# A change to a kernel

A Trainium2 kernel in raw Bass. Each change is traced through the code before it is run; then its result is given, and at the end why.

## The inputs

From the reference program:

~~~python
D_MODEL = 1024
BATCH = 1
SEQ = 512
DEPTH = 2
CTX_LEN = 256
GRID_W = 64
HEAD_DIM = 64
A_HEADS = 8
A_KV_HEADS = 2
A_WINDOW = 128
A_BLOCK = 128
B_HEADS = 8
NA_ROWS = 8
NA_COLS = 16
C_CH = 512
C_KSIZE = 31
M_HEADS = 4
M_DIM = 128
M_CHUNK = 128
N_BRANCH = 4
BRANCH_W = 512
N_EXPERTS = 16
EXPERT_FF = 1024
CAPACITY_FACTOR = 2
ROPE_BASE = 10000.0
LN_EPS = 1e-6
NEG_INF = -1e30
PROJ_SIZES = (A_HEADS * HEAD_DIM, A_KV_HEADS * HEAD_DIM, A_KV_HEADS * HEAD_DIM,
              B_HEADS * HEAD_DIM, B_HEADS * HEAD_DIM, B_HEADS * HEAD_DIM,
              2 * C_CH,
              M_HEADS * M_DIM, M_HEADS * M_DIM, M_HEADS * M_DIM, M_HEADS * M_DIM, 4 * M_HEADS)
PROJ_W = sum(PROJ_SIZES)
kernel_name = 'hybrid_dit_parallel_mixers_ec_moe'
_drawn_inputs = setup_inputs
def setup_inputs(seed: int = 0) -> dict:
    key = jax.random.key(seed)
    ks = jax.random.split(key, 40)
    f32 = jnp.float32
    D = D_MODEL
    beta = (8.0 * DEPTH) ** -0.25
    nrm = lambda k, shape, s: jax.random.normal(k, shape, f32) * s
    f_bias = jnp.linspace(3.0, 6.0, M_HEADS, dtype=f32)[None, :]
    mlstm_gate_b = jnp.concatenate([nrm(ks[10], (DEPTH, M_HEADS), 0.1), f_bias + nrm(ks[11], (DEPTH, M_HEADS), 0.1),
                                    nrm(ks[12], (DEPTH, M_HEADS), 0.1), f_bias + nrm(ks[13], (DEPTH, M_HEADS), 0.1)], axis=-1)
    return {
        'x': nrm(ks[0], (BATCH, SEQ, D), 1.0),
        'c': nrm(ks[1], (BATCH, D), 1.0),
        'ctx': nrm(ks[2], (BATCH, CTX_LEN, D), 1.0),
        'c_ctx': nrm(ks[3], (D,), 1.0),
        'w_mod': nrm(ks[4], (DEPTH, D, 6 * D), 0.5 * D ** -0.5),
        'b_mod': nrm(ks[5], (DEPTH, 6 * D), 0.02),
        'w_in': nrm(ks[6], (DEPTH, D, PROJ_W), D ** -0.5),
        'attn_sink': nrm(ks[7], (DEPTH, A_HEADS), 0.5),
        'na_rpb': nrm(ks[8], (DEPTH, B_HEADS, 2 * NA_ROWS - 1, 2 * NA_COLS - 1), 0.1),
        'conv_w': nrm(ks[9], (DEPTH, C_KSIZE, C_CH), C_KSIZE ** -0.5),
        'conv_b': nrm(ks[14], (DEPTH, C_CH), 0.02),
        'conv_ln_g': 1.0 + nrm(ks[15], (DEPTH, C_CH), 0.02),
        'conv_ln_b': nrm(ks[16], (DEPTH, C_CH), 0.02),
        'mlstm_gate_b': mlstm_gate_b,
        'w_branch': nrm(ks[17], (DEPTH, N_BRANCH, BRANCH_W, D), beta * BRANCH_W ** -0.5),
        'w_gate': nrm(ks[18], (DEPTH, D, N_BRANCH * D), D ** -0.5),
        'b_gate': nrm(ks[19], (DEPTH, N_BRANCH * D), 0.02),
        'w_out': nrm(ks[20], (DEPTH, D, D), beta * D ** -0.5),
        'ln1_g': 1.0 + nrm(ks[21], (DEPTH, D), 0.02),
        'ln1_b': nrm(ks[22], (DEPTH, D), 0.02),
        'w_router': nrm(ks[23], (DEPTH, D, N_EXPERTS), D ** -0.5),
        'w_exp_gate': nrm(ks[24], (DEPTH, N_EXPERTS, D, EXPERT_FF), D ** -0.5),
        'w_exp_up': nrm(ks[25], (DEPTH, N_EXPERTS, D, EXPERT_FF), D ** -0.5),
        'w_exp_down': nrm(ks[26], (DEPTH, N_EXPERTS, EXPERT_FF, D), beta * EXPERT_FF ** -0.5),
        'ln2_g': 1.0 + nrm(ks[27], (DEPTH, D), 0.02),
        'ln2_b': nrm(ks[28], (DEPTH, D), 0.02),
    }
def setup_inputs(seed=0):
    import zlib
    import numpy as np
    out = dict(_drawn_inputs(seed))
    spreads = {}
    factors = {'attn_sink': 64.0,
     'na_rpb': 64.0,
     'conv_b': 8.0,
     'conv_ln_g': 24.61,
     'conv_ln_b': 24.16,
     'b_gate': 8.0}
    for name, (base, spread) in spreads.items():
        noise = np.random.default_rng([zlib.crc32(name.encode()), seed]).standard_normal(out[name].shape)
        drawn = base * np.exp(spread * noise) if base else spread * noise
        out[name] = __import__('jax').numpy.asarray(drawn.astype(out[name].dtype))
    for name, factor in factors.items():
        out[name] = (out[name] * factor).astype(out[name].dtype)
    return out
~~~

## The kernel

This version passes the check below. Parts that the changes do not touch are left out, as marked.

~~~python
import concourse.bass as bass
from concourse import mybir
from contextlib import ExitStack, contextmanager
import numpy as np
P = 128
D = 1024
KD = D // P
DEPTH = 2
LAT, CTX = 512, 256
TOK = LAT + CTX
TL, TC = LAT // P, CTX // P
NT = TL + TC
# ... lines 13 to 16 left out
MU = 2 * MH
KS = 31
HALO = KS // 2
BW = 512
FB = BW // P
NBR = 4
E = 16
CAPL, CAPC = 2 * LAT // E, 2 * CTX // E
CAP = CAPL + CAPC
# ... lines 26 to 30 left out
RING = 4
TLAG, OLAG = 2, 3
NPROB, NSOFT, NTURN = 3, 5, 3
WB = 2048
QC = WB // KD
NCH = 512
# ... lines 37 to 39 left out
MV = P + 1
MOD_BLOCKS = 6 * D // QC
MOD_FIRST = 8
IN_BLOCKS = 22
EXP_BLOCKS = 12
MIX_SPLITS = IN_BLOCKS + 2 * 2 * NBR
# ... lines 46 to 53 stand in the diff
S_CONV, S_AB, S_D, S_O, S_MERGE = 0, 4, 14, 20, 22
ROPE_AT = (12, 15, 17, 19, 25, 28)
def expert_block(b):
# ... lines 57 to 61 left out
    before = sum(g < b for g in G_SPLITS)
# ... lines 63 to 69 left out
def ring_plan(l):
    def pair(g, i):
        return [("mod", layer, 2 * p + b) for layer, p in MOD_GROUPS[g][i:i + 1] for b in range(2)] if l == 0 else []
    plan = [("mod", 0, b) for b in range(MOD_FIRST)] + pair(0, 0) + pair(0, 1) if l == 0 else []
    for q in range(IN_BLOCKS):
        if q in MOD_AB:
            plan += pair(*MOD_AB[q])
        if q in MOD_D:
            plan += pair(*MOD_D[q])
# ... lines 79 to 90 stand in the diff
B_EXP = [FIRST[l] + len(PLAN[l]) for l in range(DEPTH)]
ORD = [{key: FIRST[l] + i for i, key in enumerate(PLAN[l])} for l in range(DEPTH)]
def split_block(l, q):
# ... lines 94 to 96 left out
a_max rows1_in router_in slots slots_out rows2_in acc_zero put_zero e_put e_val pair_in xg x2 x_out mod_cols modb_in mod_moved mod_stored modt_in mod_turned h_tmp h_hi h_done xhat_T
conv_glu rope_done rope_rot conv_sum conv_sq conv_sumsq a_exp a_scores a_probT a_turned a_out a_values m_cum
m_u m_uT m_cm m_cmT m_nM m_args m_rows m_scores m_arg m_keys m_weights m_wrow m_qh m_num m_mm m_kw m_state m_outer o_sig o_mm o_gated o_out
o_turned z_part p_y xn xn_hi xn_lo h2_tmp xn_T r_logits r_aff r_affT r_slotT g_out g_mm e_acc e_hid e_turned e_hH e_hL
# ... lines 101 to 103 left out
""".split()
# ... lines 105 to 111 left out
def outs_before(l, i):
    return sum(outs for _, _, _, outs in half_steps(l)[:i])
# ... lines 114 to 127 left out
class Chain:
    def __init__(self, eng, sem):
        self.eng, self.sem, self.n, self.at = eng, sem, 0, None
# ... lines 131 to 133 left out
    def wait(self, lag=0):
        self.eng.wait_ge(self.sem, self.n - lag if self.at is None else self.at + self.n - lag)
# ... lines 136 to 138 left out
        self.sem, self.before, self.now = sem, 0, 0
# ... lines 140 to 142 left out
    def at(self, v):
        return self.sem, v + self.before
    def next_layer(self):
        self.before, self.now = self.before + self.now, 0
# ... lines 147 to 152 left out
class Parts:
# ... lines 154 to 160 left out
    def by(self, b, j):
        return (self.ring_used, 1) if self.place[b, j] is None else self.early.by(1)
    def of(self, b, j):
        n = self.place[b, j]
        return (self.ring_used, b + 1) if n is None else self.early.at(n)
def build(nc, A, out):
# ... lines 167 to 171 left out
    with ctx:
# ... lines 173 to 178 left out
        def S(name, l=None):
            assert (name in LAYER_SIGNALS) == (l is not None), name
            return sems[name]
        mod_d = nc.dram_tensor("mod_d", (DEPTH, 2, 6 * D), f32, kind="Internal").ap()
        x_d = nc.dram_tensor("x_d", (NT, P, D), f32, kind="Internal").ap()
# ... lines 184 to 189 left out
        hx = ctx.enter_context(nc.sbuf_tensor("hx", [P, 2 * KD * TOK], f32r))
        area = sb("area", [P, AREA])
        consts = sb("consts", [P, 4 * P + 3 * P])
        s2T = sb("s2T", [P, KD, 2])
# ... lines 194 to 199 left out
        ps = ctx.enter_context(nc.psum_tensor("ps", [P, 8, 512], f32))
# ... lines 201 to 205 left out
        def cut(t, at, *shape):
            n = int(np.prod(shape))
            assert at + n <= t.shape[1], (at, n, t.shape)
            v = t[:, at:at + n]
            if len(shape) == 2:
                v = v.rearrange("p (a b) -> p a b", a=shape[0])
            if len(shape) == 3:
                v = v.rearrange("p (a b c) -> p a b c", a=shape[0], b=shape[1])
            return v, at + n
# ... lines 215 to 217 left out
        ys, work = area[:, 0:NBR * FB * TOK], area[:, NBR * FB * TOK:AREA]
        WORK = AREA - NBR * FB * TOK
        h_hi, h_lo, _ = parts_of(hx, 0, KD, TOK)
        xn_hi, xn_lo, _ = parts_of(hx, 0, NT, D)
        y_v = [cut(ys, i * FB * TOK, FB, TOK)[0] for i in range(NBR)]
        mod_row, o = cut(work, 0, MOD_FIRST * QC)
# ... lines 224 to 232 stand in the diff
                if runs and runs[-1][0] == layer:
                    runs[-1][3] += 1
                else:
# ... lines 236 to 238 left out
        xhat, _ = cut(ys, o, NT, D)
        htmp, _ = cut(work, 0, 2, KD, P)
# ... lines 241 to 244 left out
        vB, _ = cut(ys, 2 * FB * TOK, NT, BW)
# ... lines 246 to 259 left out
        hD, _ = cut(ys, 0, NT, BW)
# ... lines 261 to 266 left out
        lf_c, _ = cut(mcols, o2, NT, MU)
# ... lines 268 to 277 left out
        m_row, _ = cut(work, oD, 3, P)
        sig_o, _ = cut(work, oG, 2, QC)
        zT, _ = cut(work, WORK - KD * TOK, KD, TOK)
# ... lines 281 to 287 left out
        h2t, _ = cut(work, 0, 2, KD, P)
        wr, _ = cut(work, 2 * D, KD, E)
# ... lines 290 to 299 left out
        xgT, _ = cut(ys, 0, KD, E, CAP)
        acc, o = cut(work, 0, NT, D)
        pair, o = cut(work, o, 2, TOK)
# ... lines 303 to 315 left out
        rows2, _ = cut(ys, NT * D, 4, D)
# ... lines 317 to 347 left out
        class Split:
# ... lines 349 to 353 left out
            def mixers_to(self, l, end):
                key = "split" + self.which
                for q in range(state.get((key, l), 0), min(end, MIX_SPLITS)):
                    n = split_block(l, q)
                    if self.which == "hi":
                        self.eng.wait_ge(ring_in[n % RING], 16 * (n // RING + 1))
                        if q >= 2:
                            self.eng.wait_ge(ring_used, split_block(l, q - 2) + 1)
                        nc.scalar.activation(part[:, q % 2, 0, :], raw[:, n % RING, :], ACT.Copy).then_inc(S("split_h"), 1)
                    else:
                        self.eng.wait_ge(S("split_h"), l * (MIX_SPLITS + EXP_BLOCKS * E) + q + 1)
                        self.tt.tensor_tensor(part[:, q % 2, 1, :], raw[:, n % RING, :],
                                              part[:, q % 2, 0, :].bitcast(f32), ALU.subtract).then_inc(S("split_p"), 1)
                    state[key, l] = q + 1
# ... lines 368 to 376 left out
        def layer(l):
            @block.sync
            def _(sp):
# ... lines 380 to 391 left out
                def load(src, k, cols):
                    nonlocal n
                    slot_free(n)
                    dst = raw[:, n % RING, :]
                    if k:
                        dst = dst.rearrange("p (k n) -> p k n", k=k)
                        src = src[:, cols:cols + WB // k].rearrange("(k p) n -> p k n", p=P)
                    sp.dma_start(dst, src).then_inc(ring_in[n % RING], 16)
# ... lines 400 to 416 left out
                with sp.Fori(0, E // 2) as i:
                    for j in range(2 * EXP_BLOCKS):
# ... lines 419 to 424 left out
                        src = A[name][l, bass.ds(i * 2 + j // EXP_BLOCKS, 1), kh * NCH:(kh + 1) * NCH, c:c + NCH]
                        sp.dma_start(raw[:, (n0 + j) % RING, :].rearrange("p (k n) -> p k n", k=4),
                                     src.rearrange("a (k p) n -> p (a k) n", p=P)).then_inc(ring_in[(n0 + j) % RING], 16)
# ... lines 428 to 430 left out
            def _(pool):
                st = state.setdefault("pool", Stages(pool))
                load = nc.gpsimd.dma_start
                split = Split(pool, "lo")
# ... lines 435 to 438 left out
                for dst, name in ((consts[:, :], "consts"), (s2T[:, :, :], "cT"), (iotas[:, :], "iotas"))[:3 if l == 0 else 0]:
                    load(dst, A[name]).then_inc(S("const_in"), 16)
                full = tiles_out(l)
                def load_mod_bias(g):
                    if g:
                        pool.wait_ge(*S("mod_moved", 0).at(g))
                    for layer, p, i, n in mod_runs(g):
                        src = A["b_mod"][layer:layer + 1, 4 * P * p:4 * P * (p + n)].rearrange("o (q c n) -> c o q n", q=n, c=4)
                        for c in range(4):
                            load(mod_tiles(g)[32 * c:32 * c + 2, 1, i * P:(i + n) * P].rearrange("s (q n) -> s q n", q=n),
                                 src[c].to_broadcast([2, n, P])).then_inc(*S("modb_in", 0).by(16))
                def store_mod(g):
                    pool.wait_ge(*S("mod_moved", 0).at(g + 1))
                    for layer, p, i, n in mod_runs(g):
                        dst = mod_d[layer, :, 4 * P * p:4 * P * (p + n)].rearrange("s (q c n) -> c s q n", q=n, c=4)
                        for c in range(4):
                            load(dst[c], mod_tiles(g)[32 * c:32 * c + 2, 0, i * P:(i + n) * P].rearrange("s (q n) -> s q n", q=n)
                                 ).then_inc(*S("mod_stored", 0).by(16))
# ... lines 457 to 480 left out
                if l == 0:
                    load_mod_bias(0)
                nc.gpsimd.memset(cpad, 0.0).then_inc(*S("conv_zero", l).by(1))
                if l == 0:
                    store_mod(0)
                split.mixers_to(l, 1)
                st.leave()
                split.mixers_to(l, 2)
                if l == 0:
                    stored(0)
                    load_mod_bias(1)
# ... lines 492 to 494 left out
                if l == 0:
                    store_mod(1)
                    load_mod_bias(2)
                    store_mod(2)
                pool.wait_ge(*S("conv_tapped", l).at(1))
                load(yc_d[:, :, 0:full * P], yc[:, :, 0:full * P]).then_inc(*S("yc_out", l).by(16))
                split.mixers_from(l, S_D)
                split.mixers_to(l, S_D + 1)
# ... lines 503 to 505 left out
                def load_bias(i):
                    _, hh, n = head_pairs(l)[withbias[i]]
# ... lines 508 to 510 left out
                for i in range(len(withbias)):
                    if i == 2:
                        split.mixers_to(l, S_D + 2)
# ... lines 514 to 519 left out
                if l == 0:
                    load_mod_bias(3)
                split.mixers_to(l, S_O)
                if l == 0:
                    store_mod(3)
                split.mixers_to(l, S_O + 1)
# ... lines 526 to 529 left out
                split.mixers_to(l, S_O + 2)
# ... lines 531 to 535 left out
                                                ALU.mult).then_inc(*S("m_qh", l).by(1))
                st.leave()
                if l == 0:
                    load_modt(0, 2, 4)
# ... lines 540 to 546 stand in the diff
                    load(rows1[:, v, :], src.to_broadcast([P, D])).then_inc(*S("rows1_in", l).by(16))
                load(wr, A["w_router"][l].rearrange("(k p) e -> p k e", p=P)).then_inc(*S("router_in", l).by(16))
                for t in range(full + 1):
                    if t < full:
# ... lines 551 to 554 left out
                        pool.wait_ge(*S("xn", l).at(t))
                        load(x1_d[t - 1], xt[:, (t - 1) % 2, :]).then_inc(*S("x1_out", l).by(16))
                pool.wait_ge(*S("x1_out", l).at(16 * full))
# ... lines 558 to 572 stand in the diff
                h0 = l * (MIX_SPLITS + EXP_BLOCKS * E) + MIX_SPLITS
                with turns(pool, E // 2) as i:
                    for j in range(2):
                        e = i * 2 + j
                        pool.wait_ge(ring_used, i * 2 * EXP_BLOCKS + (B_EXP[l] + EXP_BLOCKS * j - 4))
                        src = xgT[:, :, bass.ds(e, 1), :].rearrange("p k a c -> p k (a c)")
                        nc.gpsimd.tensor_copy(xg_hi, src).then_inc(*S("xg", l).by(1))
                        pool.drain()
                        nc.gpsimd.tensor_tensor(xg_lo, src, xg_hi.bitcast(f32), ALU.subtract
                                                ).then_inc(*S("xg", l).by(1))
                        pool.wait_ge(*S("e_put", l).at(i * 2 + j + 1))
                        for v in range(2):
                            load(pair[0:CAPL, v, 0:LAT], slot_d[l, v, bass.ds(e, 1), 0:LAT].to_broadcast([CAPL, LAT])
                                 ).then_inc(*S("pair_in", l).by(16))
                            if full == NT:
                                load(pair[CAPL:CAP, v, LAT:TOK],
# ... lines 589 to 596 left out
                for v, src in enumerate((mod_d[l, 0:1, 5 * D:6 * D], mod_d[l, 1:2, 5 * D:6 * D],
                                         A["ln2_g"][l:l + 1, :], A["ln2_b"][l:l + 1, :])):
                    load(rows2[:, v, :], src.to_broadcast([P, D])).then_inc(*S("rows2_in", l).by(16))
# ... lines 600 to 602 left out
                for t in range(full):
                    pool.wait_ge(*S("x2", l).at(t + 1))
                    dst = x_d[t] if l < DEPTH - 1 else out[0, t * P:(t + 1) * P, :]
                    load(dst, x2v[:, t, :]).then_inc(*S("x_out", l).by(16))
# ... lines 607 to 610 left out
            def _(pe):
                st = state.setdefault("pe", Stages(pe))
                mm = nc.tensor.matmul
# ... lines 614 to 629 left out
                def passes(dst, pairs):
                    for i, (a, b) in enumerate(pairs):
                        last = mm(dst, a, b, start=i == 0, stop=i == len(pairs) - 1)
                    return last
                def feature_major(bank, w, c, toks):
                    for a, b, bk in toks:
                        last = passes(ps[:, bank + bk, 0:b - a],
# ... lines 637 to 639 left out
                def token_major(dst, w, c0, c1, t):
                    return passes(dst, [(h[:, k, t * P:(t + 1) * P], w[u][:, k, c0:c1]) for k in range(KD)
                                        for h, u in ((h_hi, 0), (h_hi, 1), (h_lo, 0))])
                full = tiles_out(l)
                even = [(0, TOK // 2, 0), (TOK // 2, TOK, 1)]
# ... lines 645 to 655 stand in the diff
                def turn_modt(rows):
                    pe.wait_ge(*S("modt_in", l).at(2 * rows))
                    nc.tensor.transpose(ps[:, 4, 0:rows], modt[0:rows, :], ident[0:rows, 0:rows]
                                        ).then_inc(*S("mod_turned", l).by(1))
                if l == 0:
                    for c in range(MOD_FIRST):
                        w = take()
                        passes(psf[0:2, c * QC:(c + 1) * QC], [(s2T[:, k, :], w[:, k, :]) for k in range(KD)]).then_inc(ring_used, 1)
# ... lines 664 to 673 left out
                for t in range(NT):
# ... lines 675 to 680 left out
                    if l == 0 and t < 2:
                        mod_pair(0, t)
# ... lines 683 to 693 left out
                def project(name, groups, done, depth, between={}, ahead={}):
                    pa = group_parts(name, l, groups)
                    block, w = None, None
                    for g, (b, j, _, kind, what, _) in enumerate(groups):
# ... lines 698 to 705 left out
                        bank = 2 * (g % depth)
                        if kind == "f":
                            last = feature_major(bank, w, j * P, some if what[0] == "q" else even)
                        else:
                            last = token_major(ps[:, bank, 0:P + 4 * MH] if what == "vA" else ps[:, bank, 0:QC],
                                               w, 0, P + 4 * MH if what == "vA" else QC, j)
                        last.then_inc(*pa.by(ORD[l]["in", b], j))
                def rope(j):
# ... lines 714 to 718 left out
                    src = y_v[0][:, j, 0:LAT] if j < FB else kA[:, j - FB, 0:LAT]
                    mm(ps[:, 6, :], rot, src, start=True, stop=True).then_inc(*S("rope_rot", l).by(1))
                project("ab_part", AB_GROUPS, S("ab_out", l), 3,
                        {0: lambda: pe.wait_ge(*S("conv_glu", l).at(3)), 2: lambda: pe.wait_ge(*S("conv_glu", l).at(4)),
                         **{ROPE_AT[j]: lambda j=j: rope(j) for j in range(6)}},
                        {} if l else {b: lambda at=at: mod_pair(*at) for b, at in MOD_AB.items()})
                st.leave()
                us, gs = head_pairs(l), turn_groups(l)
                def values(w):
                    u, b0, nb = gs[w]
                    kind, hh, t = us[u]
                    tiles = key_tiles(kind, t)
                    pe.wait_ge(*S("a_probT", l).at(w + 1))
                    if b0 == 0 and u >= 2:
                        pe.wait_ge(*S("a_out", l).at(u - 1))
                    for b in range(b0, b0 + nb):
                        for h2 in range(2):
                            c = hh // 2 * HD if kind == "A" else (2 * hh + h2) * HD
                            v = (vA if kind == "A" else vB)[:, tiles[b], c:c + HD]
                            last = mm(ps[h2 * HD:(h2 + 1) * HD, 6 + u % 2, 0:P], v,
                                      probT[:, w % NTURN, (2 * (b - b0) + h2) * P:(2 * (b - b0) + h2 + 1) * P],
                                      start=b == 0, stop=b == len(tiles) - 1)
                    last.then_inc(*S("a_values", l).by(1))
# ... lines 742 to 793 left out
                mm(ps[:, 1, 0:NT * MU], ones, lf_c[:, :, :], start=True, stop=True).then_inc(*S("m_cum", l).by(1))
# ... lines 795 to 800 left out
                mm(ps[:, 3, 2 * nr:3 * nr], ones[0:nr, :], m_row[0:nr, 2, 0:nr], start=True, stop=True).then_inc(*S("m_cmT", l).by(1))
# ... lines 802 to 804 left out
                def front(i):
                    j, d, ch, outs = hs[i]
                    c, io = slice(ch * P, (ch + 1) * P), outs_before(l, i)
                    if outs:
# ... lines 809 to 817 left out
                        for q in range(MH):
                            last = mm(ps[:, 2 + io % 2, q * P:(q + 1) * P], kD[:, q, c], y_v[3][:, q, c], start=True, stop=True)
# ... lines 820 to 827 left out
                for i, (j, d, ch, outs) in enumerate(hs):
                    if i + 1 < len(hs):
                        front(i + 1)
                    if outs:
# ... lines 832 to 838 left out
                        for q in range(MH):
                            dst = ps[:, 4 + q // 2, q % 2 * MV:(q % 2 + 1) * MV]
                            last = mm(dst, m_pt[:, io % 2, q, :], vD[:, ch, q, :], start=True, stop=j == 0)
                            if j:
                                last = mm(dst, m_qw[:, io % 2, q, :], cst[:, d * MH + q, :], start=False, stop=True)
                        last.then_inc(*S("m_mm", l).by(1))
                    if i < last_state:
# ... lines 846 to 848 left out
                        for q in range(MH):
                            last = mm(ps[:, 6 + q // 2, q % 2 * MV:(q % 2 + 1) * MV], m_kt[:, i % 2, q, :], vD[:, ch, q, :],
# ... lines 851 to 878 left out
                for it in range(2 * NBR):
                    i = BRANCHES[it % NBR]
                    if it == NBR - 1:
                        pe.wait_ge(*S("ya_in", l).at(16))
                    wb = None
                    for j in range(FB):
                        if j % 2 == 0:
                            wg = take_split()
                        if g >= 2:
                            pe.wait_ge(*S("z_part", l).at(g - 1))
                        feature_major(4 * (g % 2), wg, j % 2 * P, some).then_inc(*pa.by(*gate_part(l, it, j)))
                        if wb is None:
                            m_ = ORD[l]["branch", it]
                            pe.wait_ge(ring_in[m_ % RING], 16 * (m_ // RING + 1))
                            wb = raw[:, m_ % RING, :].rearrange("p (k n) -> p k n", k=FB)
                        for a, b, bk in some:
                            last = passes(ps[:, 4 * (g % 2) + 2 + bk, 0:b - a],
                                          [(wb[:, k, j * P:(j + 1) * P], y_v[i][:, k, a:b]) for k in range(FB)])
# ... lines 897 to 902 stand in the diff
                for t in range(full + 2):
                    if t < full:
                        if t >= 2:
# ... lines 906 to 918 left out
                    if t >= 2:
                        pe.wait_ge(*S("h2_tmp", l).at(t - 1))
                        if t == 2:
                            pe.wait_ge(*S("router_in", l).at(16))
                        passes(ps[:, 6, (t - 2) * E:(t - 1) * E], [(h2t[:, t % 2, k, :], wr[:, k, :]) for k in range(KD)]
# ... lines 924 to 940 stand in the diff
                last.then_inc(*S("r_slotT", l).by(1))
                st.leave()
                g = 0
# ... lines 944 to 969 left out
                with turns(pe, E // 2) as i:
                    for j in range(2):
                        pe.wait_ge(*S("xg", l).at(i * 4 + 2 * j + 2))
                        for b in range(EXP_BLOCKS):
# ... lines 974 to 980 left out
                            if b < 8:
                                bank, (x_hi, x_lo) = b // 2, (xg_hi, xg_lo)
                            else:
                                bank, (x_hi, x_lo) = 5 + b % 2, (hd_hi, hd_lo)
# ... lines 985 to 988 left out
                            for a, (x, y) in enumerate(pairs):
                                last = mm(ps[0:CAP, bank, :], x, y, start=kh == 0 and a == 0, stop=kh == 1 and a == len(pairs) - 1)
# ... lines 991 to 1007 left out
            def _(act):
# ... lines 1009 to 1011 left out
                split = Split(act, "hi")
                if l == 0:
                    act.wait_ge(S("const_in"), 48)
                    fn(s2T[:, :, :], s2T[:, :, :], ACT.Silu).then_inc(S("silu"), 1)
# ... lines 1016 to 1052 left out
                def copies(name, groups, done, depth, between={}):
                    pa = group_parts(name, l, groups)
                    for g, (b, j, count, _, what, idx) in enumerate(groups):
# ... lines 1056 to 1060 left out
                        bank = 2 * (g % depth)
# ... lines 1062 to 1071 left out
                        else:
                            dst = {"qA": y_v[0], "kA": kA, "qB": y_v[1], "kB": kB, "qD": y_v[3], "kD": kD}[what]
# ... lines 1074 to 1174 left out
                for it in range(2 * NBR):
                    for j in range(FB):
                        act.wait_ge(*pa.of(*gate_part(l, it, j)))
                        if g >= 2:
                            act.wait_ge(*S("z_part", l).at(g - 1))
                        col = it // NBR * FB + j
                        bank, bcol = 4 * (g % 2), mgate_b[:, BRANCHES[it % NBR], col:col + 1]
# ... lines 1182 to 1208 left out
                for k in range(KD):
                    for grp in range(3 if ctx_out else 2):
                        act.wait_ge(*S("g_mm", l).at(g + 1))
                        s = grp // 2
                        dst = xgT[:, k, 8 * grp:8 * grp + 8, 0:CAPL] if grp < 2 else xgT[:, k, :, CAPL:CAP]
# ... lines 1214 to 1221 left out
                def hi(i, s):
                    act.wait_ge(ring_in[(r0 + s) % RING], i * (16 * body // RING) + 16 * ((r0 + s) // RING + 1))
                    act.wait_ge(ring_used, i * body + (r0 + s - 2))
                    src = raw[:, (r0 + s) % RING, :].rearrange("p (k n) -> p k n", k=4)
                    fn(expert_part(s, 0), src, ACT.Copy).then_inc(S("split_h"), 1)
# ... lines 1227 to 1261 left out
            def _(dve):
# ... lines 1263 to 1272 left out
                def result(bank, v):
                    if ctx_out:
                        return ps[:, bank:bank + 2, 0:TOK // 2], even(v)
                    return ps[:, bank, :], v[:, 0:LAT]
                def standardise(src, dst, sf, var, std, count):
                    for half in range(2):
                        own(V.bn_stats(sf[:, 6 * half:6 * half + 6], src[:, half * 512:(half + 1) * 512]))
# ... lines 1280 to 1282 left out
                    V.tensor_scalar(sf[:, 14:15], sf[:, 13:14], EPS, None, ALU.add).then_inc(*var.by(1))
# ... lines 1284 to 1286 left out
                    return V.tensor_scalar(dst, src, sf[:, 12:13], sf[:, 16:17], ALU.subtract, ALU.mult)
# ... lines 1288 to 1292 left out
                    own(standardise(xall[:, t, :], xhat[:, t, :], stat[:, t % 2, :], S("var", l), S("std", l), t + 1))
                def move_mod(g):
                    banks = mod_tiles(g)
                    dve.wait_ge(ring_used, max(ORD[0]["mod", layer, 2 * p + 1] for layer, p in MOD_GROUPS[g]) + 1)
# ... lines 1297 to 1306 stand in the diff
                    for v in range(v0, v1):
                        V.tensor_scalar(modc[:, v, :, :].rearrange("p k s -> p s k"),
                                        ps[:, 4, (v - v0) * 2 * KD:(v - v0 + 1) * 2 * KD].rearrange("p (s k) -> p s k", s=2),
                                        float(v % 2), None, ALU.add)
                if l == 0:
                    dve.wait_ge(*S("mod_bias", l).at(16))
                    for c in range(0, MOD_FIRST, 2):
                        dve.wait_ge(ring_used, c + 2)
                        V.tensor_tensor(mod_row[0:2, c * QC:(c + 2) * QC], psf[0:2, c * QC:(c + 2) * QC],
                                        mod_bias[0:2, c * QC:(c + 2) * QC], ALU.add).then_inc(*S("mod_row", l).by(1))
                    dve.wait_ge(*S("mod_cols", l).at(1))
                    for v in range(2):
                        src = ps[:, 4, v * 2 * KD:(v + 1) * 2 * KD].rearrange("p (k s) -> p k s", k=KD)
                        V.tensor_scalar(modc[:, v, :, :], src, float(v % 2), None, ALU.add)
# ... lines 1321 to 1323 left out
                for u in range(NT):
                    if l == 0 and u == 1:
                        move_mod(0)
# ... lines 1327 to 1331 left out
                split = Split(dve, "lo", V)
                segs = [(0, 0, LAT), (LSEG, LAT, CTX)] if ctx_out else [(0, 0, LAT)]
                chains = 2 * len(segs)
                taps = [(tap, j, src, dst, size) for c in range(2) for tap in range(KS) for j in (2 * c, 2 * c + 1)
                        for src, dst, size in segs]
# ... lines 1337 to 1344 left out
                def convolve(count):
                    for _ in range(min(count, len(taps))):
                        tap, j, src, dst, size = taps.pop(0)
                        y = yc[:, j, dst:dst + size]
                        x = cpad[:, j, src + tap:src + tap + size]
                        if tap == 0:
                            if j % 2 == 0 and dst == 0:
                                dve.wait_ge(*S("conv_glu", l).at(j + 2))
                            own(V.tensor_scalar(y, x, conv_c[:, j, 0:1], conv_c[:, j, KS:KS + 1], ALU.mult, ALU.add))
                        else:
                            own.wait(chains - 1)
                            own(V.scalar_tensor_tensor(y, x, conv_c[:, j, tap:tap + 1], y, ALU.mult, ALU.add))
                dve.wait_ge(*S("conv_zero", l).at(1))
                split.mixers_from(l, 2)
                split.mixers_to(l, 3)
                glu(0)
                glu(1)
                split.mixers_to(l, 4)
                convolve(16)
                split.mixers_to(l, S_AB + 1)
# ... lines 1365 to 1369 left out
                split.mixers_to(l, S_AB + 2)
# ... lines 1371 to 1398 left out
                for s in range(len(us) + OLAG):
                    if s < len(us):
# ... lines 1401 to 1410 left out
                        for h2 in range(2):
                            row = prob[:, s % NPROB * 2 + h2, :]
                            floor = sink_b[:, 2 * hh + h2:2 * hh + h2 + 1] if kind == "A" else NEG
                            if nl:
                                o = P if t == 0 else 0
                                add = band[:, o:o + nl] if kind == "A" else bias[:, 2 * (i % 2) + h2, :]
# ... lines 1417 to 1468 left out
                for j in range(FB):
                    p_, y = result(6, y_v[2][:, j, :])
                    V.scalar_tensor_tensor(y, p_, -1.0 / BW, y, ALU.mult, ALU.add).then_inc(*S("conv_cent", l).by(1))
# ... lines 1472 to 1475 left out
                V.tensor_scalar(y, p_, 1.0 / BW, EPS, ALU.mult, ALU.add).then_inc(*S("conv_var", l).by(1))
# ... lines 1477 to 1544 left out
                def carry(i):
                    j, d, ch, _ = hs[i]
# ... lines 1547 to 1553 left out
                    for q in range(MH):
                        u, o = d * MH + q, q % 2 * MV
                        last = V.scalar_tensor_tensor(cst[:, u, :], cst[:, u, :], ex_c[:, 0, j, u:u + 1],
                                                      ps[:, 6 + q // 2, o:o + MV], ALU.mult, ALU.add)
# ... lines 1558 to 1560 left out
                def divide(i):
# ... lines 1562 to 1580 left out
                    for q in range(MH):
                        h = hD[:, ch, q * P:(q + 1) * P]
                        last = V.scalar_tensor_tensor(h, num[:, q // 2, q % 2, 0:P], den[:, 2, q:q + 1], h, ALU.mult, ALU.add)
# ... lines 1584 to 1611 left out
                for it in range(2 * NBR):
                    if l == 0 and it == NBR:
                        dve.wait_ge(*S("mod_stored", 0).at(64 * sum(len(mod_runs(k)) for k in range(4))))
                    for j in range(FB):
                        dve.wait_ge(*S("z_gate", l).at(g + 1))
                        dve.wait_ge(*pa.of(ORD[l]["branch", it], j))
                        p_, s_ = result(4 * (g % 2) + 2, mg_s[:, g % 2, :])
                        z = zT[:, it // NBR * FB + j, :]
                        if it % NBR == 0:
                            V.tensor_tensor(even(z) if ctx_out else z[:, 0:LAT], p_, s_, ALU.mult).then_inc(*S("z_part", l).by(1))
                        else:
                            t_ = mg_t[:, g % 2, :]
                            V.tensor_tensor(even(t_) if ctx_out else t_[:, 0:LAT], p_, s_, ALU.mult
                                            ).then_inc(*S("z_part", l).by(1))
                            dve.wait_ge(*S("z_part", l).at(g + 1))
# ... lines 1627 to 1632 stand in the diff
                def affine(x, row_g, row_b, done):
                    own(V.tensor_tensor(x, x, row_g, ALU.mult))
                    own.wait()
                    done(V.tensor_tensor(x, x, row_b, ALU.add))
                for t in range(full + 1):
                    if t < full:
# ... lines 1639 to 1645 left out
                        own(V.scalar_tensor_tensor(x, x, ALPHA, tmp, ALU.mult, ALU.add))
# ... lines 1647 to 1671 left out
                own(V.tensor_reduce(rsm[:, 1, 0:full], af, AX, ALU.add))
# ... lines 1673 to 1680 left out
                for a, b, cap in ((0, LAT, CAPL), (LAT, TOK, CAPC))[:2 if ctx_out else 1]:
                    for _ in range(cap // 8):
# ... lines 1683 to 1688 left out
                for a, b in ((0, LAT), (LAT, TOK))[:2 if ctx_out else 1]:
                    own(V.tensor_tensor_scan(took[0:E, a:b], left[0:E, a:b], left[0:E, a:b], 0.0, ALU.add, ALU.max))
# ... lines 1691 to 1693 left out
                V.tensor_scalar(slotR[0:E, 0:nt], took[0:E, 0:nt], -1.0, None, ALU.add).then_inc(*S("slots", l).by(1))
# ... lines 1695 to 1697 left out
                for t in range(full):
# ... lines 1699 to 1702 left out
                    for dst, e0, ne in picks:
                        V.tensor_tensor(dst, slot_row[:, 0:cap].unsqueeze(1).to_broadcast([P, ne, cap]),
                                        slotT[:, t, e0:e0 + ne].unsqueeze(2).to_broadcast([P, ne, cap]), ALU.is_equal)
                st.leave()
# ... lines 1707 to 1713 stand in the diff
                nload = 4 if ctx_out else 2
                r0e = B_EXP[l]
                h0 = l * (MIX_SPLITS + EXP_BLOCKS * E) + MIX_SPLITS
                ncomb = 2 * full
                body = 2 * EXP_BLOCKS
                def rest(i, s):
                    dve.wait_ge(S("split_h"), i * body + (h0 + s + 1))
                    src = raw[:, (r0e + s) % RING, :].rearrange("p (k n) -> p k n", k=4)
                    V.tensor_tensor(expert_part(s, 1), src, expert_part(s, 0).bitcast(f32), ALU.subtract
                                    ).then_inc(S("split_v"), 1)
                def add(c, base):
                    dve.wait_ge(*S("e_comb", l).at(base + (c + 2)))
                    a = acc[:, c % full, c // full * NCH:(c // full + 1) * NCH]
                    V.tensor_tensor(a, a, ps[:, scatter_bank(c, ncomb), :], ALU.add).then_inc(*S("e_acc", l).by(1))
                def turn(i, final):
                    for s in range(body):
# ... lines 1730 to 1738 left out
                        for c in scatters(b, ncomb):
                            add(c, i * 2 * ncomb + ncomb * j)
                        sets = ((0, LAT, slice(0, CAPL)), (LAT, TOK, slice(CAPL, CAP)))[:2 if ctx_out else 1]
                        if b == 9:
                            dve.wait_ge(*S("pair_in", l).at(i * 32 * nload + 16 * nload * (j + 1)))
                            for a, z, r in sets:
                                last = V.scalar_tensor_tensor(vscr[r, a:z], pair[r, 0, a:z], slot_col[r, :], pair[r, 1, a:z],
                                                              ALU.is_equal, ALU.mult, accum_out=val[r, 0:1])
                            last.then_inc(*S("e_val", l).by(1))
                        if b == 10:
                            dve.wait_ge(*S("e_comb", l).at(i * 2 * ncomb + (ncomb * (j + 1) + 1)))
                            for a, z, r in sets:
                                last = V.tensor_scalar(put[r, a:z], pair[r, 0, a:z], slot_col[r, :], None, ALU.is_equal)
# ... lines 1752 to 1780 left out
                for c in range(ncomb):
                    add(c, E * ncomb)
# ... lines 1783 to 1796 left out
        for l in range(DEPTH):
            layer(l)
            for sem in sems.values():
# ... lines 1800 to 1867 left out
~~~

## The check

Each version is built for the chip and then run in the instruction-level simulator with its race detector on. The run must end, and the outputs must be finite and agree with the reference within bounds. A version can fail by a data race, a semaphore race, a deadlock, NaN or inf, wrong values, a read of memory that it has not written, or a refusal by the build. The simulator fills memory that was never written with NaN and refuses most reads of bytes that still belong to an earlier tile.

## Change 1, to the kernel above

~~~diff
--- before.py
+++ after.py
@@ -46,8 +46,8 @@
 G_SPLITS = (5,)
 AHEAD = 2
 MOD_GROUPS = (((0, 4), (0, 5)), ((0, 6), (0, 7), (0, 8), (0, 9)), ((0, 10), (0, 11), (1, 0)),
-              ((1, 1), (1, 2), (1, 3), (1, 4)), ((1, 5), (1, 6), (1, 7), (1, 8)), ((1, 9), (1, 10), (1, 11)))
-MOD_BANKS = (4, 7, 7, 4, 7, 5)
+              ((1, 1), (1, 2), (1, 3), (1, 4)), ((1, 5), (1, 6), (1, 7)), ((1, 8), (1, 9), (1, 10), (1, 11)))
+MOD_BANKS = (4, 7, 7, 4, None, 7)
 NG, NV = len(G_SPLITS), EXP_BLOCKS - len(G_SPLITS)
 BRANCHES = (1, 2, 3, 0)
 IN_ORDER = (10, 11, 12, 13, *range(10), *range(14, 22))
@@ -79,12 +79,14 @@
         plan.append(("in", q))
     for it in range(2 * NBR):
         plan += [("gate", it, 0), ("gate", it, 1), ("branch", it)]
+        if it in MOD_MERGE:
+            plan += pair(4, MOD_MERGE.index(it))
     plan += [("out", c) for c in range(4)]
-    for g in (4, 5):
-        for i in range(len(MOD_GROUPS[g])):
-            plan += pair(g, i)
+    for i in range(4):
+        plan += pair(5, i)
     return plan
 MOD_AB = {5: (1, 0), 6: (1, 1), 7: (1, 2), 8: (1, 3), 9: (2, 0), 10: (2, 1), 11: (2, 2)}
+MOD_MERGE = (1, 3, 5)
 MOD_D = {15: (3, 0), 16: (3, 1), 17: (3, 2), 18: (3, 3)}
 PLAN = [ring_plan(l) for l in range(DEPTH)]
 FIRST = [sum(len(p) for p in PLAN[:l]) + l * EXP_BLOCKS * E for l in range(DEPTH)]
@@ -224,9 +226,12 @@
         mod_bias, _ = cut(work, o, MOD_FIRST * QC)
         mod_ab, _ = cut(ys, 3 * FB * TOK - 8 * P, 2, 4 * P)
         mod_w, o = cut(work, WORK - 8 * P, 2, 4 * P)
+        mod_merge, _ = cut(work, 4 * TOK, 2, 4 * P)
         modt, _ = cut(work, WORK - 8 * P, P)
         def mod_tiles(g):
-            return mod_ab if g in (1, 2) else mod_w
+            return mod_ab if g in (1, 2) else mod_merge if g == 4 else mod_w
+        def mod_place(g, i):
+            return (i, 3 * P) if MOD_BANKS[g] is None else (MOD_BANKS[g], i * P)
         def mod_runs(g):
             runs = []
             for i, (layer, p) in enumerate(MOD_GROUPS[g]):
@@ -540,7 +545,11 @@
                 split.mixers_to(l, S_MERGE + 1)
                 st.leave()
                 load(ys[:, 0:FB * TOK], ya_d).then_inc(*S("ya_in", l).by(16))
+                if l == 0:
+                    load_mod_bias(4)
                 split.mixers_to(l, MIX_SPLITS)
+                if l == 0:
+                    store_mod(4)
                 st.leave()
                 for v, src in enumerate((mod_d[l, 0:1, 2 * D:3 * D], mod_d[l, 1:2, 2 * D:3 * D],
                                          A["ln1_g"][l:l + 1, :], A["ln1_b"][l:l + 1, :])):
@@ -558,15 +567,13 @@
                 st.leave()
                 nc.gpsimd.memset(acc, 0.0).then_inc(*S("acc_zero", l).by(1))
                 if l == 0:
-                    load_mod_bias(4)
+                    load_mod_bias(5)
                 pool.wait_ge(*S("slots", l).at(1))
                 for v, row in enumerate((slotR, affR)):
                     load(slot_d[l, v, :, 0:full * P], row[0:E, 0:full * P]).then_inc(*S("slots_out", l).by(16))
                 pool.wait_ge(*S("slots_out", l).at(32))
                 st.leave()
                 if l == 0:
-                    store_mod(4)
-                    load_mod_bias(5)
                     store_mod(5)
                 st.leave()
                 r0 = B_EXP[l]
@@ -645,11 +652,12 @@
                 some = even if full == NT else [(0, LAT, 0)]
                 def mod_pair(g, i):
                     if g and i == 0:
-                        pe.wait_ge(*S("mod_moved", 0).at(min(g, 4)))
+                        pe.wait_ge(*S("mod_moved", 0).at(g))
+                    bank, col = mod_place(g, i)
                     ws = [take(), take()]
                     for k in range(KD):
                         for c in range(4):
-                            last = mm(ps[32 * c:32 * c + 2, MOD_BANKS[g], i * P:(i + 1) * P], s2T[:, k, :],
+                            last = mm(ps[32 * c:32 * c + 2, bank, col:col + P], s2T[:, k, :],
                                       ws[c // 2][:, k, c % 2 * P:(c % 2 + 1) * P], start=k == 0, stop=k == KD - 1)
                             if k == KD - 1 and c % 2:
                                 last.then_inc(ring_used, 1)
@@ -897,6 +905,8 @@
                         last.then_inc(*pa.by(ORD[l]["branch", it], j))
                         g += 1
                     n += 1
+                    if l == 0 and it in MOD_MERGE:
+                        mod_pair(4, MOD_MERGE.index(it))
                 st.leave()
                 op = out_parts(l)
                 ws = [take() for _ in range(4)]
@@ -924,17 +934,15 @@
                                ).then_inc(*S("r_logits", l).by(1))
                 st.leave()
                 if l == 0:
-                    mod_pair(4, 0)
-                    mod_pair(4, 1)
+                    mod_pair(5, 0)
+                    mod_pair(5, 1)
                 pe.wait_ge(*S("r_aff", l).at(1))
                 for t in range(full):
                     last = nc.tensor.transpose(psf[0:E, 2 * 512 + t * P:2 * 512 + (t + 1) * P], aff[:, t, :], ident)
                 last.then_inc(*S("r_affT", l).by(1))
                 if l == 0:
-                    mod_pair(4, 2)
-                    mod_pair(4, 3)
-                    for i in range(3):
-                        mod_pair(5, i)
+                    mod_pair(5, 2)
+                    mod_pair(5, 3)
                 pe.wait_ge(*S("slots", l).at(1))
                 for t in range(full):
                     last = nc.tensor.transpose(ps[:, 4, t * E:(t + 1) * E], slotR[0:E, t * P:(t + 1) * P], ident[0:E, 0:E])
@@ -1297,10 +1305,13 @@
                     dve.wait_ge(*S("modb_in", 0).at(64 * sum(len(mod_runs(k)) for k in range(g + 1))))
                     if g:
                         dve.wait_ge(*S("mod_stored", 0).at(64 * sum(len(mod_runs(k)) for k in range(g))))
-                    w = len(MOD_GROUPS[g]) * P
+                    w = len(MOD_GROUPS[g])
                     for c in range(4):
                         r = slice(32 * c, 32 * c + 2)
-                        last = V.tensor_tensor(banks[r, 0, 0:w], ps[r, MOD_BANKS[g], 0:w], banks[r, 1, 0:w], ALU.add)
+                        src = ps[r, MOD_BANKS[g], 0:w * P] if MOD_BANKS[g] is not None else ps[r, 0:w, 3 * P:4 * P]
+                        dst, add = (banks[r, v, 0:w * P] if MOD_BANKS[g] is not None else
+                                    banks[r, v, 0:w * P].rearrange("p (i n) -> p i n", i=w) for v in range(2))
+                        last = V.tensor_tensor(dst, src, add, ALU.add)
                     last.then_inc(*S("mod_moved", 0).by(1))
                 def take_modt(v0, v1):
                     dve.wait_ge(*S("mod_turned", l).at(1))
@@ -1627,6 +1638,8 @@
                             own.wait()
                             own(V.tensor_tensor(z[:, 0:nt], z[:, 0:nt], t_[:, 0:nt], ALU.add))
                         g += 1
+                    if l == 0 and it == 6:
+                        move_mod(4)
                 st.leave()
                 op = out_parts(l)
                 dve.wait_ge(*S("rows1_in", l).at(64))
@@ -1707,7 +1720,6 @@
                 if not ctx_out:
                     V.memset(xgT[:, :, :, CAPL:CAP], 0.0)
                 else:
-                    move_mod(4)
                     move_mod(5)
                 st.leave()
                 m = CAP if ctx_out else CAPL
~~~

### Trace

1. Hunks in order.
   - Constants: group 4 becomes three pairs (1,5)–(1,7), and group 5 becomes four pairs (1,8)–(1,11). `MOD_BANKS` becomes `(4, 7, 7, 4, None, 7)`.
   - `ring_plan`: pairs of group 4 follow branch iterations 1, 3 and 5. Group 5 stays at the end.
   - Buffers: `mod_merge` is `work` columns 3072..4095. `mod_place` puts pair i of group 4 in PSUM bank i, columns 384..511.
   - Pool, merge stage: `load_mod_bias(4)` and `store_mod(4)` are added there.
   - Pool, router stage: only group 5 remains.
   - PE `mod_pair`: the wait becomes `mod_moved` at g, and the destination comes from `mod_place`.
   - PE merge loop: `mod_pair(4, ...)` is added after iterations 1, 3 and 5. The router gets group 5's four pairs.
   - DVE `move_mod`: a strided form over banks 0..2 is added for group 4.
   - DVE merge loop: `move_mod(4)` runs after iteration 6. The router's call is removed.

2. Ring lengths. The old tail held 4+3 pairs. The new plan holds 3 pairs in the merge and 4 at the end, so there are seven pairs either way and `FIRST` and `B_EXP` keep their values. On PE, iteration 1 takes gate, gate and branch (`n += 1`), then two mod blocks. The plan appends gate, gate, branch, then `pair(4, 0)`. At iteration 5 the index is 2, giving (1,7). PE order equals plan order.

3. Semaphore counts. Group 2 has two runs and every other group has one. `move_mod(4)` waits `modb_in` at 64·(1+1+2+1+1)=384 and `mod_stored` at 64·5=320. Pool issues the bias of group 4 after `mod_moved` reaches 4. DVE then raises it to 5, `store_mod(4)` waits for 5, and `load_mod_bias(5)` also waits for 5. `move_mod(5)` waits 448 and 384. Each count is met by earlier work.

4. Could Pool and DVE wait on each other? Pool issues the bias, then `split.mixers_to(l, MIX_SPLITS)`, then waits for `mod_moved` 5. DVE needs gate splits through iteration 6 and the bias, all issued before that Pool wait. No cycle arises between these two.

5. Does the longer ring distance starve a split? Between branch 1 and gate (2,0) there are now two blocks. Gate (2,0) therefore reuses the slot of gate (1,1), where before it reused the slot of branch 0. Gate (1,1)'s slot is freed by its split (`split_p`), and ACT's split of gate (2,0) waits for PE's last use of gate (1,0), at group 5, which waits `z_part` at 4, that is, group 3. A cycle would need ACT to split gate (2,0) before its activation of group 3. Where ACT places those splits is left out, so this stays undecided.

6. Bytes of `mod_merge`. Pool loads the bias after `st.leave()`, beside the `ya_d` load into an area of the earlier stage. `zT` starts at `WORK - 6144`. The value of `AREA`, on which `WORK` rests, and the layouts of `mg_s` and `mg_t` are left out. The offset 4·TOK fits two double buffers of TOK, but no printed line decides an overlap.

7. PSUM bytes. In layer 0 `even` is `[(0, 384, 0), (384, 768, 1)]`, so gates write columns 0..383 of banks 0,1 or 4,5, and branches do so in banks 2,3 or 6,7. Columns 384..511 are disjoint from them. Does a later gate's start destroy group 4's sums? Each pair finishes its eight k steps before any other matmul of that bank is issued, and PE writes land in order. The Trainium skill's PSUM page says `first_mm` clears bits over the bank and not data, so the finished values survive. The four values of c lie in different quadrants.

8. Operands of the new `move_mod`: `ps[r, 0:3, 384:512]` is [2, 3, 128] and the SBUF views are [2, 3, 128]. One input is from PSUM, the output is fp32 in SBUF, and the partition starts are 0, 32, 64 and 96 on every operand. This is legal for VectorE. The block at the new place is written under the same address by the three pairs, and the wait on `ring_used` for (1,7) covers them.

9. Is the bank free of other engines while `mod_pair(4, 0)` writes it? Iteration 1 covers groups 4..7.
   - Group 6 is even, so its gate is in banks 0,1 and its branch in banks 2,3.
   - Before group 7, PE waits `z_part` at 6, which proves only that groups 0..5 are consumed.
   - The printed `mod_pair` then waits for `mod_moved` 4, an old event, and for its blocks through `take()`.
   - It writes bank 0, columns 384..511, in all four quadrants.
   - ACT's read of group 6's gate from bank 0 was released when PE finished that gate. The next wait that proves it done is `z_part` at 7, before group 8, which comes after `mod_pair`.

   The columns are disjoint, but bank and quadrants are the same.

10. Does `take()` order it indirectly? The two mod blocks need the slots of branch 0, whose use ends with group 3, and of gate (1,0), which is freed by its split. The splits that group 7 needed precede group 6's activation. None of these proves ACT's read of group 6. The last pair is alike: after iteration 5 it writes bank 2 while DVE may read group 22's product from banks 2,3, with only `z_part` 22 (groups 0..21) known.

11. The DVE side. `move_mod(4)` follows iteration 6, after group 27 is consumed. PE may begin group 28 once `z_part` is 27, and group 28 writes the gate into banks 0,1 and the branch into banks 2,3. No `mod_moved` wait stands before iteration 7. DVE reads banks 0..2 while PE writes them, and ACT may then read banks 0,1 for group 28 at the same time. This overlap falls in ordinary running, since PE is driven to run one group ahead.

12. Is sharing a bank a fault when columns differ? The PSUM page states that two engines on one bank and quadrant collide even at disjoint columns. It says that colliding reads return wrong data, and that the guard must go by bank × quadrant. The merge loop's own banks were kept apart by `z_part` at g-1; the new accesses take no such wait.

13. The router remainder: group 5 uses bank 7 and `mod_w`. Its first pair waits `mod_moved` 5, which DVE sets before leaving the merge. The move runs after the slot work, and the store follows. This place shows nothing new.

14. Weighing: values, counts and ring order hold on the printed lines. The unordered accesses of banks 0..2 by PE against ACT and DVE are the fault found. They are met first at `mod_pair(4, 0)` or, with near certainty in time, at `move_mod(4)` against group 28. The unseen split placement leaves a smaller chance of a hang. If conflicts were judged by bytes alone, the disjoint columns 384..511 would let it pass. The forecast is a data race by PSUM bank.

Verdict before the run: it fails with a data race (chance of passing: 36 in 100).

### Result

The version failed with a data race.

~~~text
PsumBankConflict: PSUM bank conflict (core 0): PE WRITE(ps) and the earlier Activation READ(ps) both use PSUM bank 0, partitions 0-31, and nothing orders them: the earlier instruction is Activation instruction #569 and engine PE is only synchronized with Activation instructions through #567.
Prior Instruction I-9892 : ACT Activation wait:S[z_part]>=5 out=[dt.float32@area_set+12288:[[23072, 128], [1, 768]]] in=[dt.float32@ps_set:[[4096, 128], [512, 2], [1, 384]], dt.float32@mgate_b_set+18:[[32, 128], [1, 1]], 1, 0] func=ActivationFunctionType.Sigmoid  update:S[z_gate]++1
Current Instruction I-6118 :  PE Matmult wait:S[ring_in3]>=256 out=[dt.float32@ps_set+384:[[4096, 2], [1, 128]]] in=[dt.float32@raw_set+4096:[[8192, 128], [1, 128]], dt.float32@s2T_set:[[16, 128], [1, 2]]] start_tensor_calc=True stop_tensor_calc=False tile_size=(128, 32) tile_position=(0, 0) 
~~~

## Trying a fix

Step 9 found it: PE's matmul into `ps_set+384` meets Activation #569, group 6's sigmoid (`z_part` 5); PE knows only #567. Repair: wait `z_part` at `g - 1` before each pair, `mod_moved` 5 before group 28 (step 11), and stored group 4 before `acc` covers `mod_merge`.

~~~diff
--- before.py
+++ after.py
@@ -551,4 +551,5 @@
                 if l == 0:
                     store_mod(4)
+                    pool.wait_ge(*S("mod_stored", 0).at(64 * sum(len(mod_runs(k)) for k in range(5))))
                 st.leave()
                 for v, src in enumerate((mod_d[l, 0:1, 2 * D:3 * D], mod_d[l, 1:2, 2 * D:3 * D],
@@ -907,5 +908,8 @@
                     n += 1
                     if l == 0 and it in MOD_MERGE:
+                        pe.wait_ge(*S("z_part", l).at(g - 1))
                         mod_pair(4, MOD_MERGE.index(it))
+                    if l == 0 and it == 6:
+                        pe.wait_ge(*S("mod_moved", 0).at(5))
                 st.leave()
                 op = out_parts(l)
~~~

The counts 7, 15 and 23 prove groups 6, 14 and 22 consumed before banks 0, 1 and 2 are written. Group 28 then follows `move_mod(4)`. PE has issued groups 7, 15, 23 and 27 before the waits, so no printed cycle arises. Pool waits only for its own stores. Left-out buffers over `mod_merge`, and split placement in the longer ring, remain the risk; passing is more likely than not. Chance of passing: 75 in 100.

The patched version passed the check.

The run confirms that the four PE waits and Pool's wait leave no conflict and no deadlock that the check sees; the patched version was not run on a chip. The PE waits cure the fault and keep the new placement, giving up PE's overlap with group 6, 14, 22 or 27's consumers. The need of Pool's wait on group 4's stores is not proven.

## Why change 1 failed

The deciding rule is the bank × quadrant rule of the Trainium skill's PSUM page, which the message applies: the free columns 384..511 protect nothing. That page says such overlaps collide and colliding reads mostly return wrong data, so a chip is harmed when the two overlap in time. Before the change no modulation matmul ran inside the merge loop: the three moved pairs, (1,5) to (1,7), came after the merge's `st.leave()`, in bank 7.

The trace in hindsight. The forecast was right, and step 9 decided it. The second fault of step 10 (bank 2 against group 22's product) and that of step 11 (`move_mod(4)` against group 28) were not reached by the failing run; the patched version closes both, by its `z_part` wait before each pair and its `mod_moved` wait after iteration 6. Step 8, read literally, errs in one phrase: the three pairs write the same columns of banks 0, 1 and 2, not one address; nothing turned on it. Step 5 rested on left-out ACT split lines. The patched version keeps the same ring plan, only adds waits, and its run ended, so the longer ring distance starved no split there. Step 6 rested on left-out layouts. The message places `mg_s` at area offset 12288, the start of `work`; it shows nothing of `mg_t`. The patched version keeps `mod_merge` at the same place and passed.

To carry over. When matmuls are added to unused columns of PSUM banks that a pipelined loop still uses, check per bank and quadrant that these matmuls, and the instruction that reads them out, are ordered against every access by another engine, whatever its columns and whether it reads or writes.
